# A change to a kernel

A Trainium2 kernel in Tile. Each change is traced through the code before it is run; then its result is given, and at the end why.

## The inputs

From the reference program:

~~~python
D_MODEL = 1024
BATCH = 1
SEQ = 256
DEPTH = 1
N_META = 16
ATTN_HEADS = 4
ATTN_HEAD_DIM = 64
ATTN_VALUE_DIM = 2 * ATTN_HEAD_DIM
ATTN_WIDTH = ATTN_HEADS * ATTN_VALUE_DIM
CONV_WIDTH = D_MODEL - ATTN_WIDTH
CONV_K = 3
MIX_WIDTH = ATTN_WIDTH + CONV_WIDTH
IN_PROJ_WIDTH = 3 * ATTN_WIDTH + 3 * CONV_WIDTH
N_EXPERTS = 16
EC_CAPACITY_FACTOR = 2
D_FF_EXPERT = 2 * D_MODEL
ROPE_THETA = 10000.0
Q_BLOCK = 128
NORM_EPS = 1e-6
N_BRANCHES = 4
BRANCH_WIDTH = 512
D_FF = 4 * D_MODEL
DN_HEADS = 4
DN_HEAD_DIM = 128
DN_CONV = 4
DN_CHUNK = 64
MLA_HEADS = 4
MLA_Q_RANK = 256
MLA_KV_RANK = 128
MLA_NOPE = 128
MLA_ROPE = 64
MLA_V = 128
MLA_QK_DIM = MLA_NOPE + MLA_ROPE
SG_GROUPS = 4
SG_GROUP_DIM = 128
SG_CHUNK = 128
FOX_HEADS = 4
FOX_HEAD_DIM = 128
D_IN = sum(IN_SPLITS)
_drawn_inputs = setup_inputs
def setup_inputs(seed=0):
    out = dict(first_inputs(seed))
    for name, value in second_inputs(seed + 1).items():
        if name != "x":
            out[name + "_2"] = value
    return out
def setup_inputs(seed=0):
    import zlib
    import numpy as np
    out = dict(_drawn_inputs(seed))
    spreads = {}
    factors = {'lambda_q1': 8.0,
     'attn_subln_g': 3.729,
     'ffn_norm_g': 3.964,
     'mla_q_norm_g_2': 6.351,
     'mla_kv_norm_g_2': 3.432,
     'mla_qk_q_g_2': 6.075,
     'mla_qk_k_g_2': 6.016,
     'fox_q_norm_g_2': 4.181,
     'fox_k_norm_g_2': 4.613,
     'dn_out_norm_g_2': 3.466,
     'sg_v_norm_g_2': 4.938,
     'sg_b_s_2': 3.411}
    for name, (base, spread) in spreads.items():
        noise = np.random.default_rng([zlib.crc32(name.encode()), seed]).standard_normal(out[name].shape)
        drawn = base * np.exp(spread * noise) if base else spread * noise
        out[name] = __import__('jax').numpy.asarray(drawn.astype(out[name].dtype))
    for name, factor in factors.items():
        out[name] = (out[name] * factor).astype(out[name].dtype)
    return out
~~~

## The kernel

This version passes the check below. Parts that the changes do not touch are left out, as marked.

~~~python
from contextlib import ExitStack, nullcontext
import numpy as np
import concourse.bass as bass
import concourse.tile as tile
from concourse import mybir
F32 = mybir.dt.float32
F32R = mybir.dt.float32r
BF = mybir.dt.bfloat16
I32 = mybir.dt.int32
AF = mybir.ActivationFunctionType
ALU = mybir.AluOpType
AX = mybir.AxisListType
PSUM = bass.MemoryType.PSUM
EPS = 1e-6
NE = 16
CAP = 34
# ... lines 17 to 19 left out
CONST = {}
def _consts():
    f = np.float32
    out, at = [], 0
    def put(name, a):
        nonlocal at
        a = np.asarray(a, f)
        full = np.zeros((128, a.shape[1]), f)
        full[: a.shape[0]] = a
        CONST[name] = (at, a.shape[1], a.shape[0])
        out.append(full)
        at += a.shape[1]
# ... lines 32 to 47 left out
    return np.concatenate(out, axis=1)
# ... lines 49 to 51 left out
def persistent(g, ctx):
# ... lines 53 to 55 left out
    g.cst = ctx.enter_context(tc.tile_pool(name="cst", bufs=1))
    g.ident = g.cst.tile([128, 128], F32, name="ident")
# ... lines 58 to 70 left out
def load_ident(g):
    at, n, _ = CONST["ident"]
    g.nc.scalar.dma_start(g.ident, g.I["consts"][:, at : at + n])
def load_const(g, pool, name, tag=None, dma=None):
    at, n, rows = CONST[name]
# ... lines 76 to 80 left out
        self.tiles, self.per, self.cols = tiles, per, cols
# ... lines 82 to 100 left out
def load2(g, src, loads=1):
    nc = g.nc
    r = buffer(g)
    if r.shape[1] == 4096:
        for i in range(loads):
            cs = slice(i * 4096 // loads, (i + 1) * 4096 // loads)
# ... lines 107 to 116 left out
def chunk(g, src, a, b, cols=False, rv=None):
    rv = load(g, src, a, b) if rv is None else rv
    if cols:
        n, per = 2, b // 2
        xs = [rv[:, :, i * per : i * per + per] for i in range(2)]
    else:
        per = max(1, a // 2)
        n = a // per
        xs = [rv[:, i * per : i * per + per] for i in range(n)]
    hs, ls = zip(*(split(g, x)[:2] for x in xs))
# ... lines 127 to 152 left out
def block1(g):
    tc, nc, I = g.tc, g.nc, g.I
# ... lines 155 to 160 left out
    px = cM.enter_context(tc.tile_pool(name="px", bufs=1, side="right"))
# ... lines 162 to 169 left out
    qT = px.tile([128, 4, L1], F32, tag="qT", name="qT")
    kT = px.tile([128, 4, L1], F32, tag="kT", name="kT")
    with ExitStack() as cA:
        sm = cA.enter_context(tc.tile_pool(name="sm1", bufs=4))
        pA = cA.enter_context(tc.tile_pool(name="pA", bufs=1))
# ... lines 175 to 190 left out
        at = CONST["rot"][0]
# ... lines 192 to 207 left out
        R = pA.tile([128, L1], F32, name="R")
        R2 = pA.tile([128, L1], F32, name="R2")
        ones = pA.tile([128, 128], F32, name="ones1")
# ... lines 211 to 226 left out
        def turn(i, before):
# ... lines 228 to 317 left out
        def softmax_T(s, rows):
            nm = sm.tile([128, 2], F32, tag="nm", name="nm")
            nc.vector.tensor_reduce(nm[:rows], s[:rows, :, :L1], axis=AX.X, op=ALU.max, negate=True)
            e = wA.tile([128, 2, L1], F32, tag="e", name="e")
            sums = sm.tile([128, 2], F32, tag="sums", name="sums")
# ... lines 323 to 420 left out
        def late_loads():
            nc.sync.dma_start(gw, I["w_router"][0].rearrange("(k p) e -> p k e", p=128))
            for t, n in ((trif, "tri"), (g.iota, "iota")):
                at, cols, rows = CONST[n]
# ... lines 425 to 491 left out
                        atth = px.tile([128, 4, L1], F32R, tag="qT", name="atth")
# ... lines 493 to 514 left out
    g.rx = rx = g.cl.enter_context(tc.tile_pool(name="rx", bufs=1, **tw))
# ... lines 516 to 519 left out
    g.S = rx.tile([128, 2, 8, CAP], F32R, name="S")
# ... lines 521 to 523 left out
    with ExitStack() as c1:
        pB = c1.enter_context(tc.tile_pool(name="pB", bufs=1, **tw))
# ... lines 526 to 534 left out
        tri = pB.tile([128, 128], BF, name="tri")
        trim = pB.tile([16, MR], BF, name="trim")
        one = pB.tile([128, 128], BF, name="one")
# ... lines 538 to 543 left out
        four = pB.tile([128, NE], F32, name="four")
# ... lines 545 to 561 left out
        for c in range(4):
            cs = slice(c * 256, c * 256 + 256)
# ... lines 564 to 616 left out
        with tc.issue_after(ins.ins):
            nc.vector.tensor_copy(g.h[:, :, cs], p.rearrange("p (t f) -> p t f", t=2))
        ins = nc.scalar.activation(aff, z, AF.Exp)
        with tc.issue_after(ins.ins):
            nc.scalar.activation(x2[:, cs], pm[:MR, :256], AF.Copy)
        nc.vector.tensor_reduce(st, aff, axis=AX.X, op=ALU.add)
# ... lines 623 to 626 left out
        for i, (rows, col) in enumerate(TT):
            ins = nc.tensor.transpose(affT_p[:NE, col : col + rows], aff[:rows, i], g.ident[:rows, :rows])
# ... lines 629 to 640 left out
        nc.scalar.activation(selm.rearrange("p (o t) -> p o t", o=3), mb(affT[:, 0:16], 3), AF.Relu, scale=-1.0)
        p = pt.tile([128, 512], F32, tag="pt", name="sel_p")
        for i, (rows, col) in enumerate(TT):
# ... lines 644 to 646 left out
            nc.tensor.transpose(p[:rows, i * NE : i * NE + NE], src, g.ident[:NE, :NE])
# ... lines 648 to 652 left out
        for i in range(2):
# ... lines 654 to 657 left out
            ins = nc.tensor.matmul(o, tri, st3[:, i], start=False, stop=True)
# ... lines 659 to 665 left out
        ph = c1.enter_context(tc.tile_pool(name="hs", bufs=2, side="right", **tw))
        for i in range(2):
            a = rt.tile([128, 1024], F32R, tag=f"hh{i}", name=f"hh{i}")
            b = rt.tile([128, 1024], F32R, tag=f"hl{i}", name=f"hl{i}")
            hs = ph.tile([128, 1024], F32, tag="hs", name="hs")
            with tc.issue_after(late):
                nc.scalar.activation(a, g.h[:, i], AF.Copy, scale=r[:, i : i + 1])
            with tc.issue_after(late):
                nc.scalar.activation(hs, g.h[:, i], AF.Copy, scale=r[:, i : i + 1])
            nc.gpsimd.tensor_tensor(b, hs, a.bitcast(F32), op=ALU.subtract)
# ... lines 676 to 678 left out
        ml = slice(32, 48)
# ... lines 680 to 683 left out
        nc.gpsimd.tensor_tensor(g.hm[ml], x2[ml], g.hm[ml].bitcast(F32), op=ALU.subtract)
def places(g, hf):
    nc = g.nc
    es = slice(hf * 8, hf * 8 + 8)
    io = g.iota.rearrange("p (o c) -> p o c", o=1)
    ps = g.pos[:, :, es].rearrange("p t (e o) -> p t e o", o=1)
    for i in range(3):
        rows = MR if i == 2 else 128
        nc.vector.tensor_tensor(
            g.Sm if i == 2 else g.S[:, i],
            io[:rows].to_broadcast([rows, 8, CAP]),
            ps[:rows, i].to_broadcast([rows, 8, CAP]),
            op=ALU.is_equal,
        )
def weigh(g, hf):
    es = slice(hf * 8, hf * 8 + 8)
    for i in range(2):
        ins = g.nc.gpsimd.tensor_tensor(
            g.Sg[:, i, :, 0:CAP],
            g.S[:, i].bitcast(F32),
            g.aff[:, i, es].rearrange("p (e o) -> p e o", o=1).to_broadcast([128, 8, CAP]),
# ... lines 705 to 707 left out
def gather(g, ps):
    nc = g.nc
    parts = [(h[i], g.S[:, i]) for i in range(2) for h in (g.hh, g.hl)] + [(g.hm, g.Sm)]
    for k in range(8):
        p = ps.tile([128, 512], F32, tag="mt", name="gat_p")
        o = p[:, : 8 * CAP]
        for n, (h, S) in enumerate(parts):
            nc.tensor.matmul(
                o, h.rearrange("t (c p k) -> t c k p", c=4, k=2)[:, k // 2, k % 2], S.rearrange("p e c -> p (e c)"),
# ... lines 717 to 724 left out
def moe(g, pc):
    tc, nc, I = g.tc, g.nc, g.I
    HALF = (slice(0, 64), slice(64, 128))
    with ExitStack() as c:
# ... lines 729 to 734 left out
        for e in range(g.NEXP):
# ... lines 736 to 747 left out
            for i in range(2):
                for n in range(2):
                    nc.tensor.matmul(
                        sT_p[HALF[n], i * 128 : i * 128 + 128], g.Sg[:, i, e % 8], g.ident, start=True, stop=True
# ... lines 752 to 756 left out
            for nm, weights in (("g", I["w_gate"]), ("u", I["w_up"])):
                p = ps.tile([128, 2, 512], F32, tag="p" + nm, bufs=1, name="p" + nm)
                for c in range(4):
                    rows = weights[0, e, c * 256 : c * 256 + 256]
                    for k, w in enumerate(load2(g, rows.rearrange("(p k) f -> p (k f)", k=2))):
# ... lines 762 to 764 left out
                for fh in range(2):
                    s = wk.tile([128, 512], F32, tag="s", name="s" + nm)
                    if nm == "g":
# ... lines 768 to 772 left out
                    for j in range(4):
                        nc.tensor.transpose(pt[:, j * 128 : j * 128 + 128], sv[:, j], g.ident)
                    if nm == "g":
# ... lines 776 to 787 left out
            if final:
                g.hp = [ps.tile([128, 2, 512], F32, tag=t, bufs=1, name="h_sum") for t in ("pg", "pu")]
                for i in range(2):
                    for n in range(2):
                        nc.tensor.matmul(
                            g.hp[i][:, n], g.ident, g.h[:, i, n * 512 : n * 512 + 512], start=True, stop=False
                        )
            py = ps.tile([128, 512], F32, tag="py", bufs=2, name="py")
            for q in range(4):
                rows = I["w_down"][0, e, q * 512 : q * 512 + 512].rearrange("(p k) f -> p (k f)", k=4)
                for i, w in enumerate(load2(g, rows, 2 if e == g.NEXP - 1 and q == 3 else 1)):
# ... lines 799 to 807 left out
                        pn[n], sT[HALF[n], i * 128 : i * 128 + 128], ys[HALF[n]], start=not final, stop=True
                    )
                for n in range(0 if final else 2):
                    d = g.h[:, i, n * 512 : (n + 1) * 512]
                    g.lastv = nc.vector.tensor_tensor(d, pn[n], d, op=ALU.add)
        if g.W[3]:
            keep_warm(g, g.W[3], ins, ps.tile([128, 512], F32, tag="mt", name="warm"))
    return q2
BIG = 1.0e30
def _consts2():
    f = np.float32
    out, at = [], 0
    def put(name, a):
        nonlocal at
        a = np.asarray(a, f)
        CONST[name] = (at + CONSTS1.shape[1], a.shape[1], 128)
        out.append(np.broadcast_to(a, (128, a.shape[1])))
        at += a.shape[1]
    i = np.arange(128)
    r, c = i[:, None], i[None, :]
# ... lines 828 to 838 stand in the diff
    put("inv", inv[None, :])
    return np.concatenate(out, axis=1)
CONSTS = np.ascontiguousarray(np.concatenate([CONSTS1, _consts2()], axis=1))
def params2(g, pool):
    nc, I = g.nc, g.I
    q = Ctx()
    q.todo = []
    def dma(*a):
        q.todo.append(a)
    def row(name, src, n):
        t = pool.tile([128, n], F32, name="r_" + name)
        dma(t, src.broadcast_to([128, n]))
        return t
    q.inv = load_const(g, pool, "inv", dma=dma)
    q.tri0 = load_const(g, g.rt, "tri", tag="hh1", dma=dma)
    q.rows = g.rt.tile([98, 128], F32, tag="hl0", name="p_rows")
    nc.gpsimd.memset(q.rows, 0.0)
    q.vec = pool.tile([128, 98], F32, name="p_vec")
    q.n = 0
    def vec(src):
# ... lines 859 to 893 left out
def params2_calc(g, q, pw, pw2):
# ... lines 895 to 897 left out
    nc.tensor.transpose(pw[:, 0:98], q.rows, g.ident[:98, :98])
    nc.vector.tensor_copy(q.vec, pw[:, 0:98])
    for t, c in ((q.cw, 0.5), (q.og, 0.5), (q.gq, msc), (q.gqr, msc), (q.fqg, 128 ** -0.5)):
        nc.vector.tensor_scalar(t, t, c, None, op0=ALU.mult)
    for gi in range(4):
        nc.tensor.transpose(pw2[:, gi * 128 : gi * 128 + 128], q.sgw[:, gi], g.ident)
    nc.vector.tensor_tensor(q.wsT, v4(pw2), mb(q.tri0), op=ALU.mult)
# ... lines 905 to 911 left out
    nc.vector.tensor_scalar(n, ang, float(1.0 / (2 * np.pi)), magic, op0=ALU.mult, op1=ALU.add)
    nc.vector.tensor_scalar(n, n, -magic, None, op0=ALU.add)
    c1 = 6.28125
    rest = 2 * np.pi - c1
    c2 = float((np.array([rest], np.float32).view(np.uint32) & np.uint32(0xFFFFF000)).view(np.float32)[0])
    c3 = float(np.float32(rest - c2))
# ... lines 918 to 923 left out
    nc.vector.tensor_scalar(n, n, -1.0, float(np.pi / 2), op0=ALU.mult, op1=ALU.add)
    nc.scalar.activation(q.cos, n, AF.Sin)
def hb(ap, n=4):
    rows = ap.shape[0]
    return ap.rearrange("p (h o) -> p h o", o=1).to_broadcast([rows, n, 128])
def mb(ap, n=4):
    rows, c = ap.shape
    return ap.rearrange("p (o c) -> p o c", o=1).to_broadcast([rows, n, c])
def v4(ap, n=4):
    return ap.rearrange("p (h c) -> p h c", h=n)
BANK = dict(pj="pj", ml="pj", tr="pt", dl="pd", sg="pt", at="pa", ao="pa")
BANK["as"] = "pa"
BANKS = dict(pj=3, pt=2, pd=1, pa=2)
WORK = dict(
    cu="dnu", su="dnu", cc="c1k", ae="c1k", mr="c1k", sy="c1k", so="c1k", aT="pT", hdn="hd", hml="hd", hfx="hd", hsg="hd"
)
WORKS = dict(dnu=2, c1k=2, pT=2, hd=2)
def block2(g, q):
    tc, nc, I = g.tc, g.nc, g.I
    TS = [slice(0, 128), slice(128, 256)]
    tw = dict(reuse_waits="tile")
    g.cm.close()
    g.cl.close()
    g.slots = []
    with ExitStack() as c0:
        sm = c0.enter_context(tc.tile_pool(name="sm2", bufs=3, **tw))
# ... lines 950 to 954 left out
        px = c1.enter_context(tc.tile_pool(name="px2", bufs=1, **tw))
        xh = px.tile([128, 8, 256], F32R, name="x2h")
        xl = px.tile([128, 8, 256], F32R, name="x2l")
        def to_T(hn, gain, xh, xl, ptp, ks=range(8)):
            done = []
            for k in ks:
                p = ptp("nT_p")
                for t in range(2):
                    nc.tensor.transpose(p[:, TS[t]], hn[t][:, k * 128 : (k + 1) * 128], g.ident)
                a = nc.scalar.activation(xh[:, k], p[:, :256], AF.Copy, scale=gain[:, k : k + 1])
                b = nc.vector.scalar_tensor_tensor(
                    xl[:, k], p[:, :256], gain[:, k : k + 1], xh[:, k].bitcast(F32), op0=ALU.mult, op1=ALU.subtract
# ... lines 967 to 976 left out
        for t in range(2):
            for n in range(2):
                ns = slice(n * 512, n * 512 + 512)
# ... lines 980 to 994 left out
        def bank(role, name):
            tag = BANK[role]
            return pq[tag].tile([128, 512], F32, tag=tag, name=name)
        ms = tn.tile([128, 2, 2], F32, tag="pos", name="fms")
        nc.vector.tensor_reduce(ms, ss, axis=AX.X, op=ALU.add)
# ... lines 1000 to 1012 left out
        with tc.issue_after(v.ins):
            for n in range(2):
                ns = slice(n * 512, n * 512 + 512)
                for t in range(2):
                    nc.vector.tensor_scalar(hn[t][:, ns], ys[t][:, ns], r[:, 1, t : t + 1], None, op0=ALU.mult)
        for k in range(0, 8, 2):
            with tc.issue_after(a.ins):
                a, v = to_T(hn, q.n1, xh, xl, lambda nm: bank("tr", nm), (k, k + 1))[-1]
# ... lines 1021 to 1029 left out
        def tick(n=g.TK):
            while n and live:
# ... lines 1032 to 1036 left out
                live.append(t) if t is not g.first else live.insert(g.FP, t)
# ... lines 1038 to 1046 left out
        def proj_A(col, n, done, ticks=g.TK):
            for c in range(0, n, 256):
                wh, wl = chunk(g, W[:, col + c : col + c + 256].rearrange("(k p) f -> p k f", p=128), 8, 256, cols=True)
                for j in range(2):
                    p = bank("pj", "pA_p")
                    o = p[:, :256]
                    js = slice(j * 128, j * 128 + 128)
# ... lines 1054 to 1056 left out
                        nc.tensor.matmul(o, wl[:, k, js], xh[:, k], start=False, stop=(k == 7))
                    done(c // 128 + j, o)
                    tick(ticks)
        def proj_B(col, n, ready=None):
            ps = [bank("pj", "pB_p") for _ in range(2)]
            for kh in range(2):
                wh, wl = ready[kh] if ready else chunk(
                    g, W[kh * 512 : kh * 512 + 512, col : col + n].rearrange("(k p) f -> p k f", p=128), 4, n
                )
                for k2 in range(2):
                    for t in range(2):
                        o = ps[t][:, :n]
                        for kk in (2 * k2, 2 * k2 + 1):
                            K = kh * 4 + kk
                            nc.tensor.matmul(o, xh[:, K, TS[t]], wh[:, kk], start=(K == 0), stop=False)
                            nc.tensor.matmul(o, xh[:, K, TS[t]], wl[:, kk], start=False, stop=False)
                            nc.tensor.matmul(o, xl[:, K, TS[t]], wh[:, kk], start=False, stop=(K == 7))
                    tick()
            return ps
        pm = c1.enter_context(tc.tile_pool(name="mg2", bufs=1))
        mg = pm.tile([128, 8, 256], F32, name="merged")
# ... lines 1078 to 1085 stand in the diff
        pD = c1.enter_context(tc.tile_pool(name="pD", bufs=1))
        pS = c1.enter_context(tc.tile_pool(name="pS", bufs=1))
        w2 = c1.enter_context(tc.tile_pool(name="w2", bufs=2))
        def new_branch():
            return (
                pb.tile([128, 4, 256], F32R, tag="brh", name="brh"),
                pb.tile([128, 4, 256], F32R, tag="brl", name="brl"),
            )
        def slot(tag, shape, dt=F32):
            return pS.tile(shape, dt, tag=tag, name="s" + tag)
        def work(role, shape, name):
            tag = WORK[role]
            return w2.tile(shape, F32, tag=tag, bufs=WORKS[tag], name=name)
        def heads(role, nm):
            return work(role, [128, 4, 128], nm)
        def junk(n):
            return pS.tile([128, n], BF, tag="junk", name="junk")
        def row_rstd(x, n, width, norm):
            sq = junk(width)
            ss = sm.tile([128, n], F32, tag=f"rrs{n}", name="rr_ss")
            for i in range(n):
                nc.scalar.activation(sq, x[:, i], AF.Square, accum_out=ss[:, i : i + 1])
            return rstd(g, sm, ss, 128, n, norm, tag=f"rr{n}")
        def heads_T(dst, src, gain, tsl):
            n = src.shape[1]
            p = bank("tr", "hT_p")
            for h in range(n):
                nc.tensor.transpose(p[:, h * 128 : h * 128 + 128], src[:, h], g.ident)
            pv = p[:, : n * 128].rearrange("p (h c) -> p h c", h=n)
            if gain is None:
# ... lines 1116 to 1126 left out
        qT = pD.tile([128, 4, 256], F32, tag="sC", name="dn_qT")
        kT = pD.tile([128, 4, 256], F32, tag="sA", name="dn_kT")
        vT = pD.tile([128, 4, 256], F32, tag="sB", name="dn_vT")
        def conv_silu(dst, blk, p):
# ... lines 1131 to 1133 left out
            c = work("cc", [128, 256], "dn_c")
# ... lines 1135 to 1141 left out
        abk = [pD.tile([128, 456], F32, name=f"abk{t}") for t in range(2)]
        od = [None]
        def delta():
            gg = pD.tile([128, 2, 4], F32, name="dn_g")
            beta = pD.tile([128, 2, 4], F32, name="dn_beta")
            nea = pD.tile([128, 4], F32, name="dn_nea")
# ... lines 1148 to 1156 left out
            yield
            gp = bank("dl", "g_p")
            for t in range(2):
                nc.tensor.matmul(gp[:, t * 4 : t * 4 + 4], q.bt, gg[:, t], start=True, stop=True)
                nc.tensor.matmul(gp[:, 8 + t * 4 : 12 + t * 4], q.bo, gg[:, t], start=True, stop=True)
                for c in range(2):
                    at = 16 + 8 * t + 4 * c
                    nc.tensor.matmul(gp[:, at : at + 4], q.half[:, c], gg[:, t], start=True, stop=True)
            gcs = pD.tile([128, 2, 4], F32, name="gcs")
            nc.vector.tensor_copy(gcs, v4(gp[:, 0:8], 2))
            egc = pD.tile([128, 2, 4], F32, name="egc")
            nc.scalar.activation(egc, v4(gp[:, 0:8], 2), AF.Exp)
            ekd = pD.tile([128, 2, 4], F32, name="ekd")
            nc.vector.tensor_tensor(ekd, v4(gp[:, 8:16], 2), gcs, op=ALU.subtract)
            nc.scalar.activation(ekd, ekd, AF.Exp)
            glb = pD.tile([128, 4, 4], F32, name="glb")
            nc.scalar.activation(glb, v4(gp[:, 16:32], 4), AF.Exp)
            bw = pD.tile([128, 2, 4], F32, name="bw")
            nc.vector.tensor_tensor(bw, beta, egc, op=ALU.mult)
            yield
            khT = pD.tile([128, 2, 4, 128], F32, name="khT")
            kw = pD.tile([128, 2, 4, 128], F32, name="kw")
            kd = pD.tile([128, 2, 4, 128], F32, name="kd")
# ... lines 1180 to 1191 stand in the diff
                    nc.tensor.transpose(p[:, h * 128 : h * 128 + 128], fn(h), g.ident)
                return v4(p)
            for t in range(2):
                p = four_T(lambda h: kT[:, h, TS[t]], "k_p")
                kh = heads("hdn", "kh")
                r = row_rstd(p, 4, 128, 1.0)
                nc.vector.tensor_tensor(kh, p, hb(r), op=ALU.mult)
                yield
                nc.vector.tensor_tensor(kw[:, t], kh, hb(bw[:, t]), op=ALU.mult)
                nc.gpsimd.tensor_tensor(kd[:, t], kh, hb(ekd[:, t]), op=ALU.mult)
                p = four_T(lambda h: kh[:, h], "kh_p")
                nc.scalar.activation(khT[:, t], p, AF.Copy)
                yield
                p = four_T(lambda h: vT[:, h, TS[t]], "v_p")
                nc.vector.tensor_tensor(vb[:, t], p, hb(beta[:, t]), op=ALU.mult)
                yield
            qsq = pD.tile([128, 4, 256], F32, tag="sA", name="q_sq")
            nc.scalar.activation(qsq, qT, AF.Square)
            qp = bank("dl", "qss_p")
            for t in range(2):
                for h in range(4):
                    nc.tensor.matmul(
                        qp[:, t * 4 + h : t * 4 + h + 1], qsq[:, h, TS[t]], q.ones[:, 0:1], start=True, stop=True
                    )
            rq = rstd(g, sm, qp[:, 0:8], 128, 8, 1.0, tag="rq")
# ... lines 1217 to 1224 stand in the diff
                R = bank("dl", "R_p")
# ... lines 1226 to 1295 stand in the diff
            S = None
            for c in range(4):
                t, ro = c // 2, slice(64 * (c % 2), 64 * (c % 2) + 64)
                cs = slice(64 * c, 64 * c + 64)
                vn = mk("e2" if c % 2 else "e3")
                if S is None:
                    nc.vector.tensor_copy(vn[ro], vb[ro, t])
                else:
                    p = bank("dl", "wS_p")
                    for h in range(4):
                        nc.tensor.matmul(
                            p[ro, h * 128 : h * 128 + 128], kw[:, t, h, ro], S[:, h], start=True, stop=True
                        )
                    nc.vector.tensor_tensor(vn[ro], vb[ro, t], v4(p)[ro], op=ALU.subtract)
                    yield
                if c < 3:
                    p = bank("dl", "dS_p")
                    for h in range(4):
                        nc.tensor.matmul(
                            p[:, h * 128 : h * 128 + 128], kd[ro, t, h], vn[ro, h], start=True, stop=True
                        )
                    Sn = mk("e0" if c % 2 else "e1")
                    if S is None:
                        nc.scalar.activation(Sn, v4(p), AF.Copy)
                    else:
                        nc.gpsimd.tensor_tensor(Sn, S, hb(glb[:, c]), op=ALU.mult)
                        nc.vector.tensor_tensor(Sn, v4(p), Sn, op=ALU.add)
                    yield
                p = bank("dl", "o_p")
                for h in range(4 if S is not None else 0):
                    hs = slice(h * 128, h * 128 + 128)
# ... lines 1327 to 1333 stand in the diff
                yield
        zs = [None, None]
        def dn_out(br):
            bh, bl = br
            for t in range(2):
                o = od[0][:, t]
                r = row_rstd(o, 4, 128, 128)
                y = heads("hdn", "dn_o2")
                nc.vector.tensor_tensor(y, o, hb(r), op=ALU.mult)
                nc.vector.tensor_tensor(y, y, v4(zs[t]), op=ALU.mult)
                yield
                p = bank("tr", "dnT_p")
                for h in range(4):
                    nc.tensor.transpose(p[:, h * 128 : h * 128 + 128], y[:, h], g.ident)
                nc.scalar.activation(bh[:, :, TS[t]], v4(p), AF.Copy, scale=q.og)
                nc.vector.scalar_tensor_tensor(
                    bl[:, :, TS[t]], v4(p), q.og, bh[:, :, TS[t]].bitcast(F32), op0=ALU.mult, op1=ALU.subtract
                )
                yield
        def attention(qk, vv, bias, br):
            bh, bl = br
            for h in range(4):
                es = []
                for t in range(2):
                    n = 128 * (t + 1)
                    s = bank("as", "s_p")
                    pairs = qk(h)
                    for i, (a, b) in enumerate(pairs):
                        nc.tensor.matmul(
                            s[:, :n], a[:, TS[t]], b[:, :n], start=(i == 0), stop=(i == len(pairs) - 1)
# ... lines 1364 to 1373 left out
                yield
                pp = bank("at", "pT_p")
                nc.tensor.transpose(pp[:, 0:128], es[0][:, 0:128], g.ident)
                nc.tensor.transpose(pp[:, 128:256], es[1][:, 0:128], g.ident)
                nc.tensor.transpose(pp[:, 256:384], es[1][:, 128:256], g.ident)
                pT = work("aT", [128, 384], "pT")
                nc.scalar.activation(pT, pp[:, 0:384], AF.Copy)
                yield
                o = bank("ao", "oT_p")
# ... lines 1383 to 1386 left out
                nc.vector.tensor_tensor(bl[:, h], o[:, :256], bh[:, h].bitcast(F32), op=ALU.subtract)
                yield
        def rope(dst, src, n, t):
            cs = mb(q.cos[:, t], n)
            sn = mb(q.sin[:, t], n)
            a, b = src[:, :, 0:32], src[:, :, 32:64]
            for lo, x, y, op in ((0, a, b, ALU.subtract), (32, b, a, ALU.add)):
                tm = pS.tile([128, n, 32], F32, tag=f"rtm{n}", name="r_tm")
                d = dst[:, :, lo : lo + 32]
                nc.vector.tensor_tensor(d, x, cs, op=ALU.mult)
# ... lines 1397 to 1399 left out
        def latent_c():
            ml.cTh = slot("vn", [128, 3, 256], F32R)
            ml.cTl = slot("gu", [128, 3, 256], F32R)
            for t in range(2):
# ... lines 1404 to 1412 left out
                yield
                p = bank("tr", "cT_p")
                for j in range(3):
                    nc.tensor.transpose(p[:, j * 128 : j * 128 + 128], y[:, j * 128 : j * 128 + 128], g.ident)
                for j in range(3):
                    gn = q.mq[:, j : j + 1] if j < 2 else q.mkv
                    o = p[:, j * 128 : j * 128 + 128]
                    nc.scalar.activation(ml.cTh[:, j, TS[t]], o, AF.Copy, scale=gn)
                    nc.vector.scalar_tensor_tensor(
                        ml.cTl[:, j, TS[t]], o, gn, ml.cTh[:, j, TS[t]].bitcast(F32), op0=ALU.mult, op1=ALU.subtract
                    )
                yield
        def latent_q():
# ... lines 1426 to 1428 left out
            for t in range(2):
                qs = slot("fB1", [128, 4, 192])
                for i, (a, b) in enumerate(((0, 384), (384, 768))):
                    p = bank("ml", "uq_p")
                    o = p[:, : b - a]
                    for k in range(2):
                        nc.tensor.matmul(o, ml.cTh[:, k, TS[t]], wh[:, k, a:b], start=(k == 0), stop=False)
                        nc.tensor.matmul(o, ml.cTh[:, k, TS[t]], wl[:, k, a:b], start=False, stop=False)
                        nc.tensor.matmul(o, ml.cTl[:, k, TS[t]], wh[:, k, a:b], start=False, stop=(k == 1))
                    nc.scalar.activation(qs[:, 2 * i : 2 * i + 2], o.rearrange("p (h c) -> p h c", h=2), AF.Copy)
                r = row_rstd(qs, 4, 192, 192)
                nc.vector.tensor_tensor(
                    qs, qs, r.rearrange("p (h o) -> p h o", o=1).to_broadcast([128, 4, 192]), op=ALU.mult
                )
                qr = work("mr", [128, 4, 64], "ml_qr")
                nc.vector.tensor_tensor(qr, qs[:, :, 128:192], mb(q.gqr), op=ALU.mult)
                qr2 = work("mr", [128, 4, 64], "ml_qr2")
                rope(qr2, qr, 4, t)
                heads_T(ml.qnT, qs[:, :, 0:128], q.gq, TS[t])
                heads_T(ml.qrT, qr2.rearrange("p (a b) c -> p a (b c)", b=2), None, TS[t])
                yield
        def latent_k():
# ... lines 1451 to 1455 left out
            for t in range(2):
                kn = heads("hml", "ml_kn")
                for i in range(2):
                    p = bank("ml", "ukv_p")
                    ns = slice(i * 512, i * 512 + 512)
                    nc.tensor.matmul(p, ml.cTh[:, 2, TS[t]], wh[:, 0, ns], start=True, stop=False)
                    nc.tensor.matmul(p, ml.cTh[:, 2, TS[t]], wl[:, 0, ns], start=False, stop=False)
                    nc.tensor.matmul(p, ml.cTl[:, 2, TS[t]], wh[:, 0, ns], start=False, stop=True)
# ... lines 1464 to 1476 left out
                nc.vector.tensor_tensor(kn, kn, hb(r), op=ALU.mult)
# ... lines 1478 to 1482 left out
                nc.vector.tensor_tensor(
                    k4, mb(y2), r.rearrange("p (h o) -> p h o", o=1).to_broadcast([128, 4, 64]), op=ALU.mult
                )
                heads_T(ml.knT, kn, q.gk, TS[t])
                p = bank("tr", "kT_p")
                for a in range(2):
                    nc.tensor.transpose(
                        p[:, a * 128 : a * 128 + 128], k4[:, 2 * a : 2 * a + 2].rearrange("p b c -> p (b c)"), g.ident
                    )
                for b in range(2):
                    bs = slice(64 * b, 64 * b + 64)
                    nc.scalar.activation(ml.krT[bs, b::2, TS[t]], v4(p[bs, :256], 2), AF.Copy)
                yield
        def latent():
            yield from latent_c()
            yield from latent_q()
            yield from latent_k()
# ... lines 1500 to 1505 left out
        lf = pD.tile([128, 2, 4], F32, name="lf")
        def fox_qk(col, dst, gn):
            ps = proj_B(col, 512)
            for t in range(2):
                s = heads("hfx", "fx_s")
                p = v4(ps[t])
                r = row_rstd(p, 4, 128, 128)
                nc.vector.tensor_tensor(s, p, hb(r), op=ALU.mult)
                heads_T(dst, s, gn, TS[t])
        def fox_v():
            ps = proj_B(4552, 256)
            for t in range(2):
                nc.scalar.activation(fx.v[:, t, 0:2], v4(ps[t][:, :256], 2), AF.Copy)
            ps = proj_B(4808, 260)
            for t in range(2):
                nc.scalar.activation(fx.v[:, t, 2:4], v4(ps[t][:, :256], 2), AF.Copy)
# ... lines 1522 to 1524 left out
        def forget(br):
            cp = bank("as", "cum_p")
            nc.tensor.matmul(cp[:, 0:4], q.tri, lf[:, 0], start=True, stop=True)
            nc.tensor.matmul(cp[:, 4:8], q.ones, lf[:, 0], start=True, stop=False)
            nc.tensor.matmul(cp[:, 4:8], q.tri, lf[:, 1], start=False, stop=True)
            nF = pD.tile([128, 2, 4], F32, name="nF")
            nc.vector.tensor_copy(nF, v4(cp[:, 0:8], 2))
            yield
            B = [slot("fB0", [128, 4, 128]), slot("fB1", [128, 4, 256])]
            for ct in range(2):
                dg = heads("hfx", "fdg")
                nc.gpsimd.tensor_tensor(dg, mb(g.ident), hb(nF[:, ct]), op=ALU.mult)
                p = bank("as", "nF_p")
                nc.tensor.matmul(p, q.ones, dg.rearrange("p h c -> p (h c)"), start=True, stop=True)
                for t in range(ct, 2):
                    d = B[t][:, :, ct * 128 : ct * 128 + 128]
                    nc.vector.tensor_tensor(d, v4(p), hb(nF[:, t]), op=ALU.subtract)
# ... lines 1542 to 1710 left out
        if True:
# ... lines 1712 to 1725 left out
            def ff1(f):
                wh, wl = chunk(g, I["w_ff1_2"][0, :, f * 256 : f * 256 + 256].rearrange("(k p) f -> p k f", p=128), 8, 256, cols=True)
                hs = []
# ... lines 1729 to 1745 left out
            hs = ff1(0)
# ... lines 1747 to 1756 left out
            for f in range(16):
# ... lines 1758 to 1772 left out
                hs = nxt
# ... lines 1774 to 1778 left out
def body(tc, I, out, dbg=None, hin=None, nexp=NE, N1=5, N2=2, N3=1, W=1447106000, NH=112290033, HF=24, PT=2, LEAD=2, NA=0, TK=3, FP=1, SB=2, RAW2=3, H1=1, W0=16060600):
# ... lines 1780 to 1783 left out
    g.tc, g.nc, g.I, g.out, g.dbg, g.NEXP, g.BRB = tc, tc.nc, I, out, dbg, nexp, 1
    g.nslot1, g.nslot2, g.nslot3 = N1, N2, N3
    with ExitStack() as ctx:
        persistent(g, ctx)
        pc = ctx.enter_context(tc.tile_pool(name="pc2", bufs=1))
        g.cm, g.cl = ExitStack(), ExitStack()
# ... lines 1790 to 1799 left out
        else:
            with ExitStack() as cw:
                pp = cw.enter_context(tc.tile_pool(name="psw", bufs=1, space=PSUM))
                pw = [pp.tile([128, 512], F32, name=f"ws_p{i}") for i in range(2)]
# ... lines 1804 to 1824 left out
    arrays, I = {}, {}
# ... lines 1826 to 1828 left out
        I[name] = nc.dram_tensor(f"in_{name}_dram", a.shape, mybir.dt.from_np(a.dtype), kind="ExternalInput").ap()
# ... lines 1830 to 1834 left out
~~~

## The check

Each version is built for the chip and then run in the instruction-level simulator with its race detector on. The run must end, and the outputs must be finite and agree with the reference within bounds. A version can fail by a data race, a semaphore race, a deadlock, NaN or inf, wrong values, a read of memory that it has not written, or a refusal by the build. The simulator fills memory that was never written with NaN and refuses most reads of bytes that still belong to an earlier tile. Tile gives a tile its slot at its first write; tiles of one tag take their slots in the order in which the code first writes them, while other ready work may be reordered; a deadlock over slots is found when the kernel is built.

## Change 1, to the kernel above

~~~diff
--- before.py
+++ after.py
@@ -828,11 +828,14 @@
     same = lambda n: (r // n) == (c // n)
     put("bt", (r <= c) & same(64))
     put("bo", same(64))
-    put("mL", np.where((r > c) & same(64), 0.0, BIG))
-    put("mU", np.where((r <= c) & same(64), 0.0, -BIG))
-    put("n16", -1.0 * same(16))
-    put("n32", -1.0 * (same(32) & ~same(16)))
-    put("n64", -1.0 * (same(64) & ~same(32)))
+    rr, cc = i[:, None] % 64, i[None, :64]
+    part = lambda n: (rr // n) == (cc // n)
+    put("mL", np.where(rr > cc, 0.0, BIG))
+    put("mU", np.where(rr <= cc, 0.0, -BIG))
+    put("n16", -1.0 * part(16))
+    put("n32", -1.0 * (part(32) & ~part(16)))
+    put("n64", -1.0 * ~part(32))
+    put("id64", rr == cc)
     put("zero", np.zeros((128, 128)))
     put("cm", np.where(c <= r, 0.0, -BIG))
     inv = (f(10000.0) ** (-np.arange(0, 64, 2, dtype=f) / f(64))).astype(f)
@@ -1078,8 +1081,8 @@
         at, end = CONST["tri"][0], CONST["inv"][0]
         cs = pm.tile([128, end - at], F32, name="consts")
         nc.sync.dma_start(cs, I["consts"][:, at:end])
-        for n in ("tri", "ones", "bt", "bo", "mL", "mU", "n16", "n32", "n64", "cm"):
-            setattr(q, n, cs[:, CONST[n][0] - at : CONST[n][0] - at + 128])
+        for n in ("tri", "ones", "bt", "bo", "mL", "mU", "n16", "n32", "n64", "id64", "cm"):
+            setattr(q, n, cs[:, CONST[n][0] - at : CONST[n][0] - at + CONST[n][1]])
         mk2 = cs[:, CONST["zero"][0] - at : CONST["zero"][0] - at + 256]
         pb = c1.enter_context(tc.tile_pool(name="pbr", bufs=2))
         pga = c1.enter_context(tc.tile_pool(name="pga", bufs=2 + 2 * g.LEAD))
@@ -1180,12 +1183,20 @@
             vb = pD.tile([128, 2, 4, 128], F32, name="vb")
             def mk(tag):
                 return pD.tile([128, 4, 128], F32, tag=tag, name="d" + tag)
-            def four(fn, nm):
+            def mkc(tag):
+                return pD.tile([128, 4, 64], F32, tag=tag, name="d" + tag)
+            HALVES = (slice(0, 64), slice(64, 128))
+            def four(fn, nm, turn=False):
                 p = bank("dl", nm)
                 for h in range(4):
-                    l, r = fn(h)
-                    nc.tensor.matmul(p[:, h * 128 : h * 128 + 128], l, r, start=True, stop=True)
-                return v4(p)
+                    for ro in HALVES:
+                        o = p[ro, h * 64 : h * 64 + 64]
+                        if turn:
+                            nc.tensor.matmul(o, fn(h, ro), g.ident[ro, ro], start=True, stop=True)
+                        else:
+                            l, r = fn(h, ro)
+                            nc.tensor.matmul(o, l, r, start=True, stop=True)
+                return v4(p[:, :256])
             def four_T(fn, nm):
                 p = bank("dl", nm)
                 for h in range(4):
@@ -1217,8 +1228,13 @@
             cq = pD.tile([128, 2, 4], F32, name="cq")
             nc.vector.tensor_scalar(cq, v4(rq[:, 0:8], 2), 128 ** -0.5, None, op0=ALU.mult)
             yield
-            MM = pD.tile([128, 2, 4, 128], F32, tag="sA", name="dn_MM")
+            MM = pD.tile([128, 2, 4, 64], F32, tag="sA", name="dn_MM")
             M32, M64 = MM[:, 0], MM[:, 1]
+            AT = pD.tile([128, 2, 4, 64], F32, name="dn_AT")
+            def chunks(x):
+                return lambda h, ro: x[ro, h]
+            def prod(x, y):
+                return lambda h, ro: (x[ro, h], y[ro, h])
             for t in range(2):
                 dg = mk("e0")
                 nc.gpsimd.tensor_tensor(dg, mb(g.ident), hb(gcs[:, t]), op=ALU.mult)
@@ -1226,70 +1242,82 @@
                 nc.tensor.matmul(R, q.ones, dg.rearrange("p h c -> p (h c)"), start=True, stop=True)
                 er = mk("e1")
                 nc.scalar.activation(er, v4(R), AF.Exp)
-                df = mk("e0")
-                nc.vector.tensor_tensor(df, v4(R), hb(gcs[:, t]), op=ALU.subtract)
-                yield
-                D, DT = mk("e2"), mk("e3")
+                df = mkc("e4")
+                for ro in HALVES:
+                    gb = gcs[ro, t].rearrange("p (h o) -> p h o", o=1).to_broadcast([64, 4, 64])
+                    nc.vector.tensor_tensor(df[ro], v4(R)[ro, :, ro], gb, op=ALU.subtract)
+                yield
+                D, DT = mkc("e2"), mkc("e3")
                 nc.vector.tensor_tensor(D, df, mb(q.mL), op=ALU.add)
                 nc.gpsimd.tensor_tensor(DT, df, mb(q.mU), op=ALU.add)
                 nc.scalar.activation(D, D, AF.Exp, scale=-1.0)
                 nc.scalar.activation(DT, DT, AF.Exp)
-                G = four(lambda h: (khT[:, t, h], khT[:, t, h]), "G_p")
-                L = mk("L")
+                G = four(lambda h, ro: (khT[:, t, h, ro], khT[:, t, h, ro]), "G_p")
+                L = mkc("L")
                 for h in range(4):
                     nc.vector.scalar_tensor_tensor(
                         L[:, h], G[:, h], beta[:, t, h : h + 1], D[:, h], op0=ALU.mult, op1=ALU.mult
                     )
                 yield
-                A = four(lambda h: (khT[:, t, h], qT[:, h, TS[t]]), "A_p")
-                nc.vector.tensor_tensor(khT[:, t], A, DT, op=ALU.mult)
+                A = four(lambda h, ro: (khT[:, t, h, ro], qT[:, h, TS[t]][:, ro]), "A_p")
+                nc.vector.tensor_tensor(AT[:, t], A, DT, op=ALU.mult)
                 nc.vector.tensor_tensor(qT[:, :, TS[t]], qT[:, :, TS[t]], er, op=ALU.mult)
                 yield
-                p = four_T(lambda h: L[:, h], "U_p")
-                N, M, X = mk("e2"), mk("e3"), mk("X")
+                p = four(chunks(L), "U_p", True)
+                N, M, X = mkc("e2"), mkc("e3"), mkc("X")
                 nc.vector.tensor_tensor(N, p, mb(q.n16), op=ALU.mult)
                 nc.vector.tensor_tensor(M, L, mb(q.n16), op=ALU.mult)
                 nc.gpsimd.tensor_tensor(M32, L, mb(q.n32), op=ALU.mult)
                 nc.gpsimd.tensor_tensor(M64, L, mb(q.n64), op=ALU.mult)
-                nc.vector.tensor_tensor(X, N, mb(g.ident), op=ALU.add)
-                yield
-                N2, M2 = mk("e0"), mk("e1")
-                p = four(lambda h: (N[:, h], M[:, h]), "M2_p")
+                nc.vector.tensor_tensor(X, N, mb(q.id64), op=ALU.add)
+                yield
+                N2, M2 = mkc("e0"), mkc("e1")
+                p = four(prod(N, M), "M2_p")
                 nc.scalar.activation(M2, p, AF.Copy)
-                p = four(lambda h: (M[:, h], N[:, h]), "N2_p")
+                p = four(prod(M, N), "N2_p")
                 nc.scalar.activation(N2, p, AF.Copy)
                 yield
-                p = four(lambda h: (M2[:, h], X[:, h]), "X1_p")
+                p = four(prod(M2, X), "X1_p")
                 nc.vector.tensor_tensor(X, p, X, op=ALU.add)
-                N4, M4 = mk("e2"), mk("e3")
-                p = four(lambda h: (N2[:, h], M2[:, h]), "M4_p")
+                N4, M4 = mkc("e2"), mkc("e3")
+                p = four(prod(N2, M2), "M4_p")
                 nc.scalar.activation(M4, p, AF.Copy)
-                p = four(lambda h: (M2[:, h], N2[:, h]), "N4_p")
+                p = four(prod(M2, N2), "N4_p")
                 nc.scalar.activation(N4, p, AF.Copy)
                 yield
-                p = four(lambda h: (M4[:, h], X[:, h]), "X2_p")
+                p = four(prod(M4, X), "X2_p")
                 nc.vector.tensor_tensor(X, p, X, op=ALU.add)
-                M8 = mk("e1")
-                p = four(lambda h: (N4[:, h], M4[:, h]), "M8_p")
+                M8 = mkc("e1")
+                p = four(prod(N4, M4), "M8_p")
                 nc.scalar.activation(M8, p, AF.Copy)
                 yield
-                p = four(lambda h: (M8[:, h], X[:, h]), "X3_p")
+                p = four(prod(M8, X), "X3_p")
                 nc.vector.tensor_tensor(X, p, X, op=ALU.add)
                 yield
                 for Mo in (M32, M64):
-                    Y, Wm = mk("e0"), mk("e2")
-                    p = four_T(lambda h: X[:, h], "Y_p")
+                    Y, Wm = mkc("e0"), mkc("e2")
+                    p = four(chunks(X), "Y_p", True)
                     nc.scalar.activation(Y, p, AF.Copy)
-                    p = four(lambda h: (Mo[:, h], X[:, h]), "Wm_p")
+                    p = four(prod(Mo, X), "Wm_p")
                     nc.vector.tensor_copy(Wm, p)
                     yield
-                    p = four(lambda h: (Y[:, h], Wm[:, h]), "X4_p")
+                    p = four(prod(Y, Wm), "X4_p")
                     nc.vector.tensor_tensor(X, p, X, op=ALU.add)
                     yield
-                pu = four(lambda h: (X[:, h], vb[:, t, h]), "u_p")
-                pw = four(lambda h: (kw[:, t, h], X[:, h]), "w_p")
-                nc.scalar.activation(vb[:, t], pu, AF.Copy)
-                nc.vector.tensor_copy(kw[:, t], pw)
+                pu = bank("dl", "u_p")
+                for h in range(4):
+                    for ro in HALVES:
+                        nc.tensor.matmul(
+                            pu[ro, h * 128 : h * 128 + 128], X[ro, h], vb[ro, t, h], start=True, stop=True
+                        )
+                nc.scalar.activation(vb[:, t], v4(pu), AF.Copy)
+                pw = bank("dl", "w_p")
+                for h in range(4):
+                    for ro in HALVES:
+                        nc.tensor.matmul(
+                            v4(pw)[:, h, ro], kw[ro, t, h], X[ro, h], start=True, stop=True
+                        )
+                nc.vector.tensor_copy(kw[:, t], v4(pw))
                 yield
             o_all = pD.tile([128, 2, 4, 128], F32, tag="sB", name="dn_o")
             od[0] = o_all
@@ -1327,7 +1355,7 @@
                     nc.tensor.matmul(p[ro, hs], qT[:, h, cs], S[:, h], start=(h == 0), stop=False)
                 for h in range(4):
                     hs = slice(h * 128, h * 128 + 128)
-                    nc.tensor.matmul(p[ro, hs], khT[ro, t, h, ro], vn[ro, h], start=(S is None), stop=(S is None or h == 3))
+                    nc.tensor.matmul(p[ro, hs], AT[ro, t, h], vn[ro, h], start=(S is None), stop=(S is None or h == 3))
                 nc.vector.tensor_tensor(o_all[ro, t], v4(p)[ro], hb(cq[ro, t]), op=ALU.mult)
                 if c < 3:
                     S = Sn
~~~

### Trace

1. The diff in order.
   - Constants: `mL`, `mU`, `n16`, `n32`, `n64` go from 128 to 64 columns, and `id64` is added.
   - Setter: slice width becomes `CONST[n][1]`, and `q.id64` is set.
   - Helpers: `mkc` makes [128,4,64] tiles. `four` writes two 64-partition halves per head into 256 columns of one "dl" bank, and can turn by a matmul with `g.ident[ro, ro]`.
   - `MM` shrinks under tag `sA`, and `AT` is new in `pD`.
   - The `t` loop: `df` moves to new tag `e4`; D, DT, L, N, M, X and the powers are compact; `A` goes to `AT` rather than `khT`; `four_T` gives way to `four(..., True)`.
   - `u_p` and `w_p` become explicit loops over h and `ro`.
   - The output loop reads `AT[ro, t, h]`.

2. Constants. `rr` is [128,1] and `cc` is [1,64], so each mask broadcasts to [128,64]. At partition 70, `rr`=6, and `rr > cc` keeps columns 0 to 5, as the old mask did for global columns 64 to 69. For `n64`, `~part(32)` inside a 64-chunk equals the old `same(64) & ~same(32)`. `id64` is 1 at column p % 64. Is `mk2` still zero followed by `cm`? The puts are still adjacent, both 128 wide, so its 256 columns hold. `id64` lies before `inv`, so it is inside the loaded `cs` tile and written by its DMA.

3. Space. Per partition: `e4` adds 4*64*4 = 1024 bytes and `AT` adds 2048. `L` and `X` fall from 2048 to 1024 each. The `cs` tile loses 5*64 columns and gains 64, net 256 columns or 1024 bytes. The sum is 3072 - 2048 - 1024 = 0. Tags e0 to e3 keep their maximum through `mk` (`dg`, `er`, `vn`), and `sA` through `kT`. No growth.

4. `df`. `v4(R)[ro, :, ro]` gives, for partitions 64 to 127, columns 64 to 127 of each head: [64,4,64], matching `gb` and `df[ro]`. Both halves of `df` are written before D and DT read it. One input is PSUM and one SBUF, legal for VectorE. D has `gcs_j - gcs_i` plus `mL` under exp with scale -1, as before. Is `dg` in e0 still read when N2 takes e0? Its reader `R_p` comes earlier, and Tile's slot release covers it.

5. `four` for G and A. `khT[:, t, h, ro]` is K=128, M=64 with output at partition 0 or 64 and 64 columns; h=3 ends at column 256. All 128 partitions by 256 columns are written before `v4(p[:, :256])` is read. Each matmul is a single group with `start=True`, so clearing bits over the bank cannot lose an accumulation: the bits are cleared, not the data. A lands as [j, i] within each chunk, and DT's `rr <= cc` mask matches.

6. `four(chunks(L), "U_p", True)`: `L[ro, h]` is K=64, M=64 and `g.ident[ro, ro]` is a 64x64 identity on the same partitions. The result is the chunk's transpose. `prod` takes both operands on the same `ro`. Old matrices were block diagonal by 64, so the products agree.
   Do the two halves collide? The row tiles are 0 and 64, and outputs are partitions 0-63 and 64-127. The Trainium skill's PSUM page says measured collisions need one bank × 32-partition quadrant, and different quadrants of one bank ran clean. These pairs share no quadrant, so on the measured rule they close, though its quoted vendor text is stricter, naming the bank.

7. `AT` against `khT`. In the output loop `AT[ro, t, h]` is [64,64], standing for old `khT[ro, t, h, ro]`. `AT[:, t]` is written for t = 0 and 1 before the loop reads it. In one bank `qT[:, h, cs]` (K=128) precedes it; that stationary operand occupies every row group, so it shares row groups with the K=64 matmul that follows. This closes.

8. `u_p`: `X[ro, h]` is K=64, M=64, `vb[ro, t, h]` is N=128, output `pu[ro, ...]`. Row tile 0 writes partitions 0-63, row tile 64 writes 64-127: the same diagonal pairs as step 6. `pu` is read by ScalarE before `vb[:, t]` is overwritten in place; Tile tracks that. With one "pd" buffer, `pw` waits on `pu`'s release, and the read of `pu` precedes it in the code, so no cycle forms.

9. `w_p`: `v4(pw)[:, h, ro], kw[ro, t, h], X[ro, h]`. `kw[ro, t, h]` is K=64 and M=128; `X[ro, h]` is N=64.
   - Trip h=0, ro=0-63: row groups 0-1, output partitions 0-127, columns 0-63 of the bank.
   - Trip h=0, ro=64-127: row groups 2-3, output partitions 0-127, columns 64-127 of the same bank.
   - Middle trip h=2: columns 256-319 from rows 0-63, then 320-383 from rows 64-127.
   - Last, h=3: columns 384-447, then 448-511.
   The whole tile is 2048 bytes, one bank. Values are right: w's columns in chunk `ro` sum only over that chunk's rows.

10. Does anything order these neighbours? Both are on TensorE with no read between, so nothing here carries a wait. The TensorE page says matmuls in differing row groups run concurrently, starting a few ns apart. Both write all four quadrants of one bank, in 64 fp32 columns. The PSUM page records this case: two TensorE writes from different row tiles of one tiling mode into one bank × quadrant raise the collision at four or more columns. Tile gives only queue order between two TensorE instructions, which does not suffice across row tiles.

11. Contrast with existing code. `moe` sends `sT[HALF[n], ...]` to `pn[n]`, indexed by row half. `dS_p` uses `kd[ro, t, h]` with one `ro` for the whole bank, evacuated before the next chunk. The old `w_p` was K=128 throughout. So the pattern in step 9 is new, repeated four times per t and for both t.

12. Weighing. Masks, shapes, first writes and space close. The `w_p` loop places two concurrent row tiles in one bank × quadrant with nothing ordering them, on every schedule. The forecast is a PSUM bank conflict, met when `w_p` for t=0 is issued.

Verdict before the run: it fails with a data race (chance of passing: 8 in 100).

### Result

The version failed with a data race.

~~~text
PsumBankConflict: PSUM bank conflict (core 0): PE WRITE(w_p_6532) and the earlier PE WRITE(w_p_6532) both use PSUM bank 5, partitions 0-31, and nothing orders them: the earlier instruction is PE instruction #4204 and engine PE is only synchronized with PE instructions through #4197. PSUM collision: two Tensor Engine matmuls from different row tiles (stationary operands at SBUF partitions 0 and 64, tiling mode 64x128) write the same PSUM bank quadrant (partitions 0-127 and 0-127) without ordering. The PE array runs different row tiles of one tiling mode concurrently; on trn2 this is NRT error 1004 (PSUM_COLLISION) at 4 or more fp32 columns per matmul and silently wrong sums at 1-2 columns.
Prior Instruction I-6533 :  PE Matmult wait:S[Activation_49]>=420 out=[dt.float32@w_p_6532_set:[[512, 128], [1, 64]]] in=[dt.float32@dX_6321_set:[[256, 64], [1, 64]], dt.float32@kw_6114_set:[[1024, 64], [1, 128]]] start_tensor_calc=True stop_tensor_calc=True tile_size=(64, 128) tile_position=(0, 0) 
Current Instruction I-6534 :  PE Matmult out=[dt.float32@w_p_6532_set+64:[[512, 128], [1, 64]]] in=[dt.float32@dX_6321_set+16384:[[256, 64], [1, 64]], dt.float32@kw_6114_set+65536:[[1024, 64], [1, 128]]] start_tensor_calc=True stop_tensor_calc=True tile_size=(64, 128) tile_position=(64, 0) 
~~~

## Trying a fix

Steps 9 and 10 name it: I-6533 (tile_position (0, 0)) and I-6534 ((64, 0)) both write `w_p_6532` in bank 5, partitions 0-127. Each row half needs its own bank. Both must read `kw` before either in-place copy, so a "tr" bank takes the second.

~~~diff
--- before.py
+++ after.py
@@ -1312,11 +1312,12 @@
                         )
                 nc.scalar.activation(vb[:, t], v4(pu), AF.Copy)
-                pw = bank("dl", "w_p")
+                pw = (bank("dl", "w_p"), bank("tr", "w2_p"))
                 for h in range(4):
-                    for ro in HALVES:
+                    for ro, p in zip(HALVES, pw):
                         nc.tensor.matmul(
-                            v4(pw)[:, h, ro], kw[ro, t, h], X[ro, h], start=True, stop=True
+                            v4(p)[:, h, ro], kw[ro, t, h], X[ro, h], start=True, stop=True
                         )
-                nc.vector.tensor_copy(kw[:, t], v4(pw))
+                for ro, p in zip(HALVES, pw):
+                    nc.vector.tensor_copy(kw[:, t, :, ro], v4(p)[:, :, ro])
                 yield
             o_all = pD.tile([128, 2, 4, 128], F32, tag="sB", name="dn_o")
~~~

Each bank now receives one row tile, so the concurrent matmuls share no bank. All eight reads of `kw[ro, t, h]` precede both copies, which read only written columns. BANKS stays at eight; `w2_p` borrows one of two "pt" slots and frees it before the yield, so a slot cycle is unlikely. The remaining risk is a later fault in the output loop that the conflict hid. Chance of passing: 88 in 100.

The patched version passed the check.

The run confirms that with `w_p` and `w2_p` in separate banks the conflict is gone and no later fault follows; the patched version was not run on a chip. The patch cures the fault without ordering the two row tiles and keeps the compact halves. It gives up a "pt" slot from the first `w2_p` write to its copy, and one copy becomes two. No other printed line shows the slip.

## Why change 1 failed

The deciding rule is on the Trainium skill's PSUM page: two TensorE writes from different row tiles of one tiling mode must not be in flight together in one bank × quadrant, and program order does not prevent it. Before the change `w_p` contracted over all 128 partitions, so each matmul was a single row tile.

A chip would meet the fault too: the page measured error 1004 at four or more fp32 columns, and here there are 64.

The trace in hindsight. Steps 9 and 10 decided it and hold. Step 6 stretched its evidence: the page's clean runs on different quadrants of one bank pair two different engines, not two TensorE row tiles. The patched version keeps those diagonal pairs in `four` and `u_p`, and the check accepts them. The vendor text quoted on that page bars different row tiles from one bank at the same time, so for a chip these pairs, step 8's included, rest on the check alone. The trace named no second fault, and the run of the patched version showed none.

To carry over. When matmuls run on different row tiles of one tiling mode, as after a split into K=64 halves, check whether their outputs share a PSUM bank and a 32-partition quadrant. If they do, and only queue order stands between them, disjoint columns do not separate them. Separate banks are one remedy, and a wait between the two is another.
